# A change to a kernel

A Trainium2 kernel in raw Bass. Each change is traced through the code before it is run; then its result is given, and at the end why.

## The inputs

From the reference program:

~~~python
D_MODEL = 1024
BATCH = 1
SEQ = 256
DEPTH = 1
HEAD_DIM = 128
HEADS_PER_GROUP = 4
ATTN_GROUPS = ((128, 1), (512, 4), (2048, 16))
N_ATTN_GROUPS = len(ATTN_GROUPS)
ATTN_HEADS = HEADS_PER_GROUP * N_ATTN_GROUPS
ATTN_QK_WIDTH = ATTN_HEADS * HEAD_DIM
ATTN_OUT_WIDTH = HEADS_PER_GROUP * HEAD_DIM
BLOCK = 128
ROPE_THETA = 500000.0
ROPE_DIM = HEAD_DIM // 4
SSM_WIDTH = 512
SSM_GROUP = 16
SSM_GROUPS = SSM_WIDTH // SSM_GROUP
SSM_STATE = 64
DT_MIN = 0.001
DT_MAX = 0.1
D_FF = -(-8 * D_MODEL // (3 * 256)) * 256
PLE_DIM = 256
EPS = 1e-6
IN_WIDTH = 3 * ATTN_QK_WIDTH + SSM_WIDTH + 2 * D_MODEL
DEPTH_2 = 2
GRID_W = 64
CTX_LEN = 256
N_MIXERS = 4
Q_BLOCK = 128
ROPE_THETA_2 = 10000.0
NORM_EPS = 1e-6
CONV_WIDTH = 31
CONV_PAD = CONV_WIDTH // 2
GQA_HEADS = 16
GQA_KV_HEADS = 4
GQA_GROUP = GQA_HEADS // GQA_KV_HEADS
GQA_HEAD_DIM = D_MODEL // GQA_HEADS
POOL_WINDOWS = (2, 4, 8, 16)
POOL_GROUP = D_MODEL // len(POOL_WINDOWS)
MLA_HEADS = 16
MLA_NOPE = 64
MLA_V = 64
def setup_inputs(seed=0):
    out = dict(first_inputs(seed))
    for name, value in second_inputs(seed + 1).items():
        if name != "x":
            out[name + "_2"] = value
    return out
def setup_inputs(seed=0):
    import zlib
    import numpy as np
    out = dict(_drawn_inputs(seed))
    spreads = {}
    factors = {'g_mix': 3.822,
     'a_re': 8.0,
     'a_im': 3.353,
     'log_dt': 3.443,
     'b_re': 4.783,
     'b_im': 4.719,
     'c_re': 4.659,
     'c_im': 4.687,
     'ctx_2': 4.027,
     'norm1_g_2': 5.177,
     'conv_b_dw_2': 8.0,
     'conv_ln_g_2': 5.015,
     'conv_ln_b_2': 8.0,
     'gqa_q_norm_2': 8.0,
     'gqa_k_norm_2': 8.0}
    for name, (base, spread) in spreads.items():
        noise = np.random.default_rng([zlib.crc32(name.encode()), seed]).standard_normal(out[name].shape)
        drawn = base * np.exp(spread * noise) if base else spread * noise
        out[name] = __import__('jax').numpy.asarray(drawn.astype(out[name].dtype))
    for name, factor in factors.items():
        out[name] = (out[name] * factor).astype(out[name].dtype)
    return out
~~~

## The kernel

This version passes the check below. Parts that the changes do not touch are left out, as marked.

~~~python
from contextlib import ExitStack
import numpy as np
import concourse.bass as bass
from concourse import mybir
ALU = mybir.AluOpType
ACT = mybir.ActivationFunctionType
F32 = mybir.dt.float32
F32R = mybir.dt.float32r
I32 = mybir.dt.int32
AX_X = mybir.AxisListType.X
P = 128
TR = 8
# ... lines 13 to 48 left out
U0, V0, Q0, K0, GATE0 = 0, 2, 8, 14, 20
K_HEADS = [0, 4, 8, 1, 5, 9, 2, 6, 10, 3, 7, 11]
ATT0 = 17
# ... lines 52 to 86 left out
def program(nc, I, out):
    ctx = ExitStack()
    with ctx:
# ... lines 90 to 253 left out
        rot_done = sem("rot_done")
        roped = sem("roped")
# ... lines 256 to 323 left out
        def in_col(l):
            if l < V0:
                return 3 * QKW + 256 * l
            if l < Q0:
                return 2 * QKW + 256 * (l - V0)
            if l < GATE0:
                return 256 * (l - Q0)
            return 3 * QKW + SSMW + 256 * (l - GATE0)
# ... lines 332 to 365 left out
        def _(sync):
# ... lines 367 to 388 left out
            for name, _ in PHASES:
# ... lines 390 to 406 left out
                if name == "out":
                    sync.wait_ge(s_used, TR)
                    sync.wait_ge(roped, 12)
# ... lines 410 to 582 left out
        def _(act):
# ... lines 584 to 626 left out
                    act.wait_ge(pt_done, n - 1)
                act.activation(pr[:, n % 2, 0:w], sm[:, 0:w], ACT.Exp, bias=stat[:, n:n + 1],
                               accum_out=stat[:, 8 + n:9 + n]).then_inc(exp_done, 1)
            def attention_pt(n):
                act.wait_ge(pt_done, n + 1)
                if n >= 1:
                    act.wait_ge(o_done, n)
                for kt in range(1 + n % 2):
                    c = act.activation(pt[:, 384 * kt:384 * kt + 384], pb[2 + kt][:, 0:384], ACT.Copy)
                c.then_inc(pt_ready, 1)
            def attention_out(n):
                c0 = 2048 + 256 * (n // 2) + 128 * (n % 2)
                act.wait_ge(o_done, n + 1)
                act.activation(ahi[:, c0:c0 + 128], pb[6][:, 0:128], ACT.Copy).then_inc(ohi_ready, 1)
            def attention_early(n):
                if 0 <= n - 4 < TR:
                    attention_out(n - 4)
                if 0 <= n - 1 < TR:
                    attention_exp(n - 1)
            def attention_late(n):
                if 0 <= n - 2 < TR:
                    attention_pt(n - 2)
            def chunk_inputs(j):
                act.wait_ge(evac["in"], 2)
                u4 = ssm_u.rearrange("p (c j) k -> p c j k", c=4)
                for s in range(4):
                    act.activation(u4[32 * s:32 * s + 32, :, j, :],
                                   u_s[32 * j:32 * j + 32, :, :].rearrange("p c (k s) -> p c k s", s=4)[:, :, :, s],
                                   ACT.Copy).then_inc(u4_ready, 1)
            def wv_copies(c):
                act.wait_ge(ba_turned, c + 1)
                if c >= 1:
                    act.wait_ge(bu_done, c)
                for s in range(2):
                    i = act.activation(wv[:, s, :, :], pb[2 + 2 * s][:, :].rearrange("p (j w) -> p j w", j=4), ACT.Copy)
                i.then_inc(wv_ready, 1)
            def gelu(pair):
                act.wait_ge(y_done, 2 * pair + 2)
                if pair == 1:
                    act.activation(ymove, pb[6][:, :], ACT.Gelu_apprx_tanh).then_inc(gelu_ready, 1)
                    return
                for j in range(4):
                    for r in range(4):
                        act.activation(u_s[32 * j:32 * j + 32, 0:2, :].rearrange("p c (k r) -> p c k r", r=4)[:, :, :, r],
                                       pb[6][32 * r:32 * r + 32, :].rearrange("p (c j k) -> p c j k", c=2, j=4)[:, :, j, :],
                                       ACT.Gelu_apprx_tanh).then_inc(gelu_ready, 1)
            def yhi(c):
                act.wait_ge(gelu_ready, 16)
                if c >= 2:
                    act.wait_ge(y_moved, 256)
                act.activation(y_tokens(ahi, c), y_source(c), ACT.Copy).then_inc(yhi_ready, 1)
            def mod_rows(n):
                if n in MOD_COLLECT:
                    act.wait_ge(mod_summed, MOD_COLLECT.index(n) + 1)
                else:
                    act.wait_ge(modraw_used, KD * (n + 1))
                if n >= 2:
                    act.wait_ge(mod_turned, n - 1)
                act.activation(mw1[:, n % 2, :], pb[MOD_BANK[n]][:, 0:256], ACT.Copy).then_inc(modrow_ready, 1)
            for l in range(28):
                p = Pos(l, l)
                attention_early(l - ATT0)
                ahead(p)
                bank = pb[l % 2][:, :].rearrange("p (a t) -> p a t", a=2)
                act.wait_ge(block_done, p.b + 1)
                if l < V0:
                    act.activation(u_s[:, 2 * l:2 * l + 2, :], bank, ACT.Copy).then_inc(evac["in"], 1)
                    if l == 1:
                        rotary_sines()
                elif l < Q0:
                    act.activation(v_s[:, :, 256 * (l - V0):256 * (l - V0) + 256], bank, ACT.Copy)\
                       .then_inc(evac["in"], 1)
                elif l < K0:
                    act.activation(q_s[:, 2 * (l - Q0):2 * (l - Q0) + 2, :], bank, ACT.Copy).then_inc(evac["in"], 1)
                elif l < GATE0:
                    act.activation(k_s[:, 2 * (l - K0):2 * (l - K0) + 2, :], bank, ACT.Copy).then_inc(evac["in"], 1)
                else:
                    if l == GATE0:
                        act.wait_ge(y_done, NBATCH)
                    act.activation(gates[:, 2 * (l - GATE0):2 * (l - GATE0) + 2, :], bank, ACT.Tanh, scale=0.5)\
# ... lines 707 to 716 stand in the diff
                attention_late(l - ATT0)
            ph[0] = "glu"
            def after_glu(l):
                p = Pos(FIRST["glu"] + l, l)
                ahead(p)
                if l % 2:
                    act.wait_ge(block_done, p.b + 1)
                    if l == 3:
                        act.wait_ge(evac["glu"], 2)
                    for s in range(2):
                        act.activation(glus[:, 512 * s:512 * s + 512], pb[(4 if l == 1 else 0) + s][:, :],
                                       ACT.Sigmoid).then_inc(gsig_ready, 1)
            for l in range(4):
                attention_early(28 - ATT0 + l)
                after_glu(l)
                attention_late(28 - ATT0 + l)
            def mix_hi(j):
                for n in (2 * j, 2 * j + 1):
                    act.wait_ge(mix_ready, n + 1)
                    act.activation(ahi[:, 512 * n:512 * n + 512], mix[:, 512 * n:512 * n + 512], ACT.Copy)\
                       .then_inc(mixhi_ready, 1)
            ph[0] = "attnproj"
            ahead(Pos(FIRST["attnproj"], 0))
            mix_hi(0)
            mix_hi(1)
            ahead(Pos(FIRST["attnproj"] + 1, 1))
            ph[0] = "out"
            each_block(act, "out", but_last("out"))
            squares(act, 1, lambda u: [(evac["out"], u + 1)])
            std(act, 1)
            last_ahead("out")
            hi_parts(act, 1)
            ph[0] = "ffn"
            def act_ffn(p):
                ahead(p)
                if p.least % 2 == 0:
                    act.wait_ge(block_done, p.b + 1)
                    if p.least >= 4:
                        act.wait_ge(evac["ffn"], p.l - 2)
                    act.activation(sg1[:, p.least // 2 % 2, :], pb[p.k][:, :], ACT.Sigmoid).then_inc(sig_ready, 1)
            def hidden_hi(l, base, total, w, h, at, l_static):
                if l_static + 2 >= total:
                    return
                s = (l_static + 2) % 4
                if l_static + 2 >= 4:
                    act.wait_ge(block_done, base + l - 1)
                act.activation(ahi[:, at + w * s:at + w * s + w], h[:, bass.ds(w * (l + 2), w)], ACT.Copy)\
                   .then_inc(hhi_ready, 1)
            def act_ffn_last(p):
                if p.least == 20:
                    for l in (-2, -1):
                        act.wait_ge(evac["ffn"], 2 * (l + 3))
                        hidden_hi(l, FIRST["down"], 11, 512, hid1, 2048, l)
                act_ffn(p)
            each_block(act, "ffn", act_ffn_last)
            ph[0] = "down"
            def act_down(p):
                hidden_hi(p.l, FIRST["down"], 11, 512, hid1, 2048, p.least)
                but_last("down")(p)
                if p.least in (2, 8):
                    mod_rows(p.least // 8)
            act.wait_ge(evac["ffn"], 22)
            each_block(act, "down", act_down, roll=False)
            act.wait_ge(p_landed, 16)
            act.activation(ahi[:, 3584:4096], pin, ACT.Copy).then_inc(phi_ready, 1)
            for u in range(4):
                act.wait_ge(evac["down"], u + 1)
                act.activation(ahi[:, 512 * u:512 * u + 512].rearrange("p (a t) -> p a t", a=2),
                               X[:, 0, 2 * u:2 * u + 2, :], ACT.Copy).then_inc(xhi_ready, 1)
            last_ahead("down")
            ph[0] = "ple"
            for l in range(5):
                p = Pos(FIRST["ple"] + l, l)
                but_last("ple")(p)
                act.wait_ge(block_done, p.b + 1)
                if l == 0:
                    for s in range(4):
                        c = act.activation(plep[:, 512 * s:512 * s + 512], pb[s][:, :], ACT.Copy)
                    c.then_inc(plep_ready, 1)
                else:
# ... lines 797 to 981 left out
        def _(dve):
# ... lines 983 to 1128 left out
                link(dve.tensor_copy(d4, mag4[:, 4 * c:4 * c + 4].unsqueeze(2).broadcast_to([P, 4, NCHUNK])))
                dve.memset(d4[:, :, 0:1], 0.0)
                dve.wait_ge(tab_ready, 2)
                if c >= 1:
                    dve.wait_ge(h_ready, c)
                dve.wait_ge(bu_done, c + 1)
                dve.tensor_tensor(x1, v, cb, ALU.mult)
                dve.tensor_tensor(x2, v, sbb, ALU.mult).then_inc(bu_used, 1)
                dve.wait_ge(bu_used, c + 1)
                dve.tensor_tensor(p1[:, 0:256], p1[:, 0:256], p2[:, 256:512], ALU.add)
                dve.tensor_tensor(p1[:, 256:512], p1[:, 256:512], p2[:, 0:256], ALU.subtract).then_inc(w_ready, 1)
                dve.wait_ge(w_ready, c + 1)
                for s in range(2):
                    i = dve.tensor_tensor_scan(g_s[:, 256 * s:256 * s + 256], decay[:, :], p1[:, 256 * s:256 * s + 256],
                                               0.0, ALU.mult, ALU.add)
                i.then_inc(g_ready, 1)
            def toeplitz(c):
                dve.wait_ge(toep_done, c + 1)
                if c >= 1:
                    dve.wait_ge(y_done, c)
                for j in range(4):
                    i = dve.scalar_tensor_tensor(toep[:, j, :], C["ident"], C["dskip"][:, 4 * c + j:4 * c + j + 1],
                                                 pb[2][:, P * j:P * j + P], ALU.mult, ALU.add)
                i.then_inc(toep_ready, 1)
            def rotate(n):
                t = q_s if n < 6 else k_s
                m = n % 6
                part = t[0:32, 2 * m:2 * m + 2, :]
                cb = rope[0:32, 0, :].unsqueeze(1).broadcast_to([32, 2, T1])
                sbb = rope[0:32, 1, :].unsqueeze(1).broadcast_to([32, 2, T1])
                if n == 0:
                    dve.wait_ge(sin_out, 4)
                dve.wait_ge(rot_done, n + 1)
                dve.tensor_tensor(rotb, pb[3][0:32, :].rearrange("p (a t) -> p a t", a=2), sbb, ALU.mult)
                link(dve.tensor_tensor(part, part, cb, ALU.mult))
                dve.tensor_tensor(part, part, rotb, ALU.add).then_inc(roped, 1)
            def attention_max(n):
                w = 384 if n % 2 == 0 else 768
                dve.wait_ge(s_done, n + 1)
                if n == 0:
                    dve.wait_ge(mask_landed, 16)
                    dve.wait_ge(ca_ready, NBATCH)
                    dve.wait_ge(bu_done, NBATCH)
                if n >= 1:
                    dve.wait_ge(exp_done, n)
                for kt in range(1 + n % 2):
                    mk = (mask0 if n % 2 == 0 else mask1)[:, 384 * kt:384 * kt + 384]
                    i = dve.scalar_tensor_tensor(sm[:, 384 * kt:384 * kt + 384], pb[4 + kt][:, 0:384],
                                                 HD ** -0.5, mk, ALU.mult, ALU.add)
                i.then_inc(s_used, 1)
                dve.wait_ge(s_used, n + 1)
                link(dve.reduce_max(stat[:, 24:25], sm[:, 0:w], AX_X))
                dve.tensor_scalar(stat[:, n:n + 1], stat[:, 24:25], -1.0, None, ALU.mult).then_inc(nmax_ready, 1)
            def attention_scale(n):
                w = 384 if n % 2 == 0 else 768
                dve.wait_ge(exp_done, n + 1)
                link(dve.reciprocal(stat[:, 25:26], stat[:, 8 + n:9 + n]))
                dve.tensor_scalar(pr[:, n % 2, 0:w], pr[:, n % 2, 0:w], stat[:, 25:26], None, ALU.mult)\
                   .then_inc(pn_ready, 1)
            def attention_lo(n):
                c0 = 2048 + 256 * (n // 2) + 128 * (n % 2)
                dve.wait_ge(ohi_ready, n + 1)
                dve.tensor_tensor(alo[:, c0:c0 + 128], pb[6][:, 0:128], ahi[:, c0:c0 + 128].bitcast(F32),
                                  ALU.subtract).then_inc(olo_ready, 1)
            def attention(n):
                if 0 <= n - 4 < TR:
                    attention_lo(n - 4)
                if 0 <= n - 1 < TR:
                    attention_max(n - 1)
                    attention_scale(n - 1)
            def store_mods(layer, turned, m0, n_m, bank):
                dve.wait_ge(mod_turned, turned)
                bias = C["bmod"][:, MODS * layer + 8 * m0:MODS * layer + 8 * (m0 + n_m)]\
                    .rearrange("p (m g n) -> p m g n", m=n_m, n=2)
                for n in range(2):
                    i = dve.tensor_tensor(
                        mods[:, layer, 8 * m0:8 * (m0 + n_m), :].rearrange("p (a n) s -> p a n s", n=2)[:, :, n, :]
                        .rearrange("p (m g) s -> p m g s", m=n_m),
                        pb[bank][:, 256 + 16 * m0:256 + 16 * (m0 + n_m)]
                        .rearrange("p (m n g s) -> p m n g s", m=n_m, n=2, g=4)[:, :, n, :, :],
# ... lines 1209 to 1217 stand in the diff
                    dve.wait_ge(ssm_landed, 32)
                if l in (3, 6, 11):
                    output_powers(l // 4, 3, 5)
                if l in (4, 7, 12):
                    output_powers(l // 5, 5, 8)
# ... lines 1223 to 1231 stand in the diff
                for s in range(2):
                    n = 2 * j + s
                    t = glut[:, 512 * n:512 * n + 512]
                    dve.wait_ge(gsig_ready, n + 1)
                    dve.tensor_tensor(t, glus[:, 512 * s:512 * s + 512], pb[(0 if j == 0 else 2) + s][:, :], ALU.mult)\
                       .then_inc(evac["glu"], 1)
                    dve.wait_ge(gate_ready, 8)
                    dve.wait_ge(evac["glu"], n + 1)
                    i = dve.tensor_tensor(t, t, area(GATES + 2048 + 512 * n, 512), ALU.mult)
                return i
            for l in range(4):
                attention(28 - ATT0 + l)
                ahead(Pos(FIRST["glu"] + l, l))
                if l % 2:
                    link(glu_half(l // 2))
            ph[0] = "attnproj"
            def mix_lo(j):
                dve.wait_ge(mixhi_ready, j + 1)
                dve.tensor_tensor(alo[:, 512 * j:512 * j + 512], mix[:, 512 * j:512 * j + 512],
                                  ahi[:, 512 * j:512 * j + 512].bitcast(F32), ALU.subtract).then_inc(mixlo_ready, 1)
            for l in range(2):
                p = Pos(FIRST["attnproj"] + l, l)
                if l == 0:
                    ahead(p)
                dve.wait_ge(block_done, p.b + 1)
                for s in range(2):
                    n = 2 * l + s
                    m = mix[:, 512 * n:512 * n + 512]
                    link(dve.tensor_tensor(m, pb[4 + n][:, :], area(GATES + 512 * n, 512), ALU.mult))
                    dve.tensor_tensor(m, m, glut[:, 512 * n:512 * n + 512], ALU.add).then_inc(mix_ready, 1)
                mix_lo(2 * l)
                mix_lo(2 * l + 1)
            ahead(Pos(FIRST["attnproj"] + 1, 1))
            ph[0] = "out"
            def wait_bank(name, u, count):
                if u < count - 1:
                    dve.wait_ge(bank_done, {"down": 0, "ff2a": 3, "ff2b": 10}[name] + u + 1)
                else:
                    dve.wait_ge(block_done, FIRST[name] + COUNT[name])
            def but_last(phase):
                def body(p):
                    if p.least < COUNT[phase] - 1:
                        ahead(p)
                return body
            def last_ahead(phase):
                ahead(Pos(FIRST[phase] + COUNT[phase] - 1, COUNT[phase] - 1))
            def add_to_x(name, p, bank):
                dve.wait_ge(block_done, p.b + 1)
                xu = X[:, 0, 2 * p.l:2 * p.l + 2, :]
                dve.tensor_tensor(xu, xu, bank[:, :].rearrange("p (a t) -> p a t", a=2), ALU.add)\
                   .then_inc(evac[name], 1)
                but_last(name)(p)
            def mod_on_dve(g):
                n, c = divmod(g, KD)
                dve.wait_ge(modraw1_landed[g % 4], 16 * (g // 4 + 1))
                dve.wait_ge(modraw_used, g)
                if n == 9 and c == 0:
                    dve.wait_ge(mod_summed, 5)
                for s in range(2):
                    a = area(MOD_SUM[n] + D * s, D)
                    w = scc[:, 2 * c + s:2 * c + s + 1]
                    if c == 0:
                        i = dve.tensor_scalar(a, modraw1[g % 4], w, None, ALU.mult)
                    else:
                        i = dve.scalar_tensor_tensor(a, modraw1[g % 4], w, a, ALU.mult, ALU.add)
                i.then_inc(modraw_used, 1)
            each_block(dve, "out", lambda p: add_to_x("out", p, pb[4 + p.l]))
            norm_gain(1, C["gffn"])
            last_ahead("out")
            ph[0] = "ffn"
            def dve_ffn(p):
                if p.least % 2 == 0:
                    ahead(p)
                    return
                r = p.least // 2 % 2
                dve.wait_ge(sig_ready, p.h + 1)
                dve.tensor_tensor(tg1[:, r, :], sg1[:, r, :], pb[(p.k + 3) % 4][:, :], ALU.mult).then_inc(th_ready, 1)
                dve.wait_ge(th_ready, p.h + 1)
                dve.wait_ge(block_done, p.b + 1)
                dve.tensor_tensor(hid1[:, bass.ds(512 * p.h, 512)], tg1[:, r, :], pb[p.k][:, :], ALU.mult)\
# ... lines 1312 to 1640 left out
        def _(pool):
# ... lines 1642 to 1747 left out
            for n in range(8):
                pool.wait_ge(evac["in"], GATE0 + n + 1)
# ... lines 1750 to 1800 left out
        def _(pe):
# ... lines 1802 to 1862 left out
            def mod_collect(n):
                pe.wait_ge(modraw_used, KD * (n + 1))
                for s in range(2):
                    for q in range(4):
                        x0 = MOD_SUM[n] + D * s + 256 * q
                        mm = pe.matmul(pb[MOD_BANK[n]][32 * q:32 * q + 32, 0:256], pickrow[:, 1 - s:33 - s],
                                       area(x0, 256), start=(s == 0), stop=(s == 1))
                mm.then_inc(mod_summed, 1)
            def mod_turn(n):
                pe.wait_ge(modrow_ready, n + 1)
                pick = C["ident"].rearrange("p (g w) -> p g w", g=4)[:, :, 0:2]
                for h in range(2):
                    x0 = 256 + 16 * MOD_ROW[n][1] + 8 * h
                    mm = pe.matmul(pb[TURN_BANK[n]][:, x0:x0 + 8], mw1[:, n % 2, P * h:P * h + P], pick,
                                   start=True, stop=True)
                mm.then_inc(mod_turned, 1)
            pe.wait_ge(cst_landed, 16)
            sums(pe, 0)
            spread(pe, 0)
            def ssm_turn(c):
                pe.wait_ge(ba_ready, c + 1)
                if c >= 1:
                    pe.wait_ge(toep_ready, c)
                for s in range(2):
                    for j in range(4):
                        mm = pe.transpose(pb[2 + 2 * s][:, P * j:P * j + P],
                                          ba[:, s, j, :, :].rearrange("p t w -> p (t w)"), C["ident"])
                mm.then_inc(ba_turned, 1)
            def ssm_bu(c):
                pe.wait_ge(wv_ready, c + 1)
                if c == 0:
                    pe.wait_ge(u4_ready, 16)
                if c >= 1:
                    pe.wait_ge(bu_used, c)
                for s in range(2):
                    for j in range(4):
                        x0 = 256 * s + NCHUNK * j
                        mm = pe.matmul(pb[5][:, x0:x0 + NCHUNK], wv[:, s, j, :], ssm_u[:, 4 * c + j, :],
                                       start=True, stop=True)
                mm.then_inc(bu_done, 1)
            def ssm_toeplitz(c):
                pe.wait_ge(ca_ready, c + 1)
                if c == 0:
                    pe.wait_ge(zero_ready, 1)
                for j in range(4):
                    for s in range(2):
                        for q in range(4):
                            mm = pe.matmul(pb[2][32 * q:32 * q + 32, P * j:P * j + P], bs[:, s, 4 * c + j, :],
                                           ca[c % 2][:, s, j, 3 - q:7 - q, :].rearrange("p t w -> p (t w)"),
                                           start=(s == 0), stop=(s == 1))
                mm.then_inc(toep_done, 1)
            def ssm_y(c):
                pe.wait_ge(toep_ready, c + 1)
                pe.wait_ge(h_ready, c + 1)
                if c >= 2:
                    pe.wait_ge(gelu_ready, 16)
                for j in range(4):
                    y = pb[6][:, 256 * (c % 2) + NCHUNK * j:256 * (c % 2) + NCHUNK * (j + 1)]
                    pe.matmul(y, toep[:, j, :], ssm_u[:, 4 * c + j, :], start=True, stop=False)
                    for s in range(2):
                        mm = pe.matmul(y, ca[c % 2][:, s, j, 4:8, :].rearrange("p t w -> p (t w)"), h_s[:, s, j, :],
                                       start=False, stop=(s == 1))
                mm.then_inc(y_done, 1)
            def rotation(n):
                t, m = (q_s if n < 6 else k_s), n % 6
                pe.wait_ge(evac["in"], Q0 + n + 1)
                if n >= 1:
                    pe.wait_ge(roped, n)
                pe.matmul(pb[3][0:32, :], C["rotg"][0:32, 0:32], t[0:32, 2 * m:2 * m + 2, :],
                          start=True, stop=True).then_inc(rot_done, 1)
            def scores(n):
                h, qt = n // 2, n % 2
                if qt == 0:
                    pe.wait_ge(roped, (8, 9, 11, 12)[h])
                if n >= 1:
                    pe.wait_ge(s_used, n)
                for kt in range(1 + qt):
                    for g in range(NG):
                        mm = pe.matmul(pb[4 + kt][:, P * g:P * g + P], q_s[:, NHG * g + h, P * qt:P * qt + P],
                                       k_s[:, K_HEADS.index(NHG * g + h), P * kt:P * kt + P], start=True, stop=True)
# ... lines 1943 to 1948 stand in the diff
                    for g in range(NG):
                        x0 = 384 * kt + P * g
                        mm = pe.transpose(pb[2 + kt][:, P * g:P * g + P], pr[:, n % 2, x0:x0 + P], C["ident"])
                mm.then_inc(pt_done, 1)
            def weigh(n):
                h, qt = n // 2, n % 2
                pe.wait_ge(pt_ready, n + 1)
                if n == 0:
                    pe.wait_ge(evac["in"], GATE0)
                    pe.wait_ge(gelu_ready, 17)
                if n >= 1:
                    pe.wait_ge(olo_ready, n)
                for kt in range(1 + qt):
                    for g in range(NG):
                        mm = pe.matmul(pb[6][:, 0:128], v_s[:, kt, P * (NHG * g + h):P * (NHG * g + h) + P],
                                       pt[:, 384 * kt + P * g:384 * kt + P * g + P],
                                       start=(kt == 0 and g == 0), stop=(kt == qt and g == NG - 1))
                mm.then_inc(o_done, 1)
            def attention(n):
                if 0 <= n < TR:
                    scores(n)
                if 0 <= n - 2 < TR:
                    turn_probs(n - 2)
                if 0 <= n - 3 < TR:
                    weigh(n - 3)
            for l in range(28):
                p = Pos(l, l)
                if l >= 2:
                    pe.wait_ge(evac["in"], l - 1)
                if V0 <= l < Q0:
                    token_block(p, T1, 2)
                else:
                    feature_block(p, KD, lambda m: half(l % 2, m), 0, T1,
# ... lines 1982 to 1994 stand in the diff
            for l in range(4):
                if l == 0:
                    pe.wait_ge(evac["in"], 28)
                if l == 1:
                    pe.wait_ge(s_used, TR)
                if l == 2:
                    pe.wait_ge(pt_ready, TR)
                if l == 3:
                    pe.wait_ge(evac["glu"], 2)
                b0 = (0, 4, 2, 0)[l]
                feature_block(Pos(FIRST["glu"] + l, l), 4, lambda m: half(b0 + m // 2, m % 2), 3072, T1)
                attention(28 - ATT0 + l)
            pe.wait_ge(olo_ready, TR)
            for l in range(2):
                feature_block(Pos(FIRST["attnproj"] + l, l), 4, lambda m: half(4 + 2 * l + m // 2, m % 2), 2048, T1)
            for l in range(4):
                feature_block(Pos(FIRST["out"] + l, l), KD, lambda m: half(4 + l, m), 0, T1,
                              (lambda c: pe.wait_ge(mixlo_ready, c // 2 + 1)) if l == 0 else None)
            sums(pe, 1)
            spread(pe, 1)
            def pe_ffn(p):
                if p.least >= 4:
                    pe.wait_ge(evac["ffn"], 2 * p.h - 2)
                feature_block(p, KD, lambda m: half(p.k, m), 0, T1,
                              (lambda c: wait_norm(pe, 1, c)) if p.least == 0 else None)
            each_block(pe, "ffn", pe_ffn)
            for l in range(11):
                pe.wait_ge(hlo_ready, l + 1)
                row_block(Pos(FIRST["down"] + l, l), 2048, T1, l == 10, 4)
                if l == 1:
                    pe.wait_ge(evac["ffn"], 22)
                if l in (1, 7):
                    mod_collect(l // 7)
                if l in (3, 9):
                    mod_turn(l // 9)
            pe.wait_ge(plo_ready, 1)
            pe.wait_ge(mod_ready, 1)
            for l in range(5):
                p = Pos(FIRST["ple"] + l, l)
                if l == 0:
                    feature_block(p, 2, lambda m: half(m // 2, m % 2), 3584, T1)
                else:
                    feature_block(p, KD, lambda m: half(3 + l, m), 0, T1,
                                  (lambda c: pe.wait_ge(xlo_ready, c // 2 + 1)) if l == 1 else None)
                if l == 2:
                    pe.wait_ge(plep_ready, 1)
                    for u in range(4):
                        pe.wait_ge(ctx_squares, u + 1)
                        quad_sums(pe, pb[1][:, 256:320], flat(SQ_AT[3], u), 64, u == 0, u == 3).then_inc(ctx_summed, 1)
            pe.wait_ge(ctx_rstd, 1)
            spread_quads(pe, pb[2][:, 256:512], rstd[:, 256:320], 64).then_inc(ctx_spread, 1)
            sums(pe, 2)
            for u in range(4):
                pe.wait_ge(fin_sq, u + 1)
                quad_sums(pe, pb[1][:, 0:64], fin_q[:, 2 * u:2 * u + 2, :].rearrange("p c t -> p (c t)"), 64, u == 0, u == 3)\
                    .then_inc(fin_summed, 1)
            mod_pieces(16, 4)
            pe.wait_ge(rstd_ready, ROOT[3])
            spread_quads(pe, pb[2][:, 0:256], rstd[:, 64:128], 64).then_inc(spread_done, 1)
            pe.wait_ge(fin_rstd, 1)
            spread_quads(pe, pb[4][:, 0:256], rstd[:, 0:64], 64).then_inc(fin_spread, 1)
            def pw1_block(l):
                p = Pos(FIRST["pw1"] + l, l)
                if l == 2:
                    pe.wait_ge(fin_done, 1)
                if l >= 3:
                    pe.wait_ge(u_ready, 2 * ((l - 3) // 2 + 1))
                if l == 5:
                    pe.wait_ge(conv_out, 2)
                feature_block(p, KD, lambda m: pb[pw1_bank(l) + m][:, :], 0, 512,
                              (lambda c: wait_norm(pe, 3, c)) if l == 0 else None)
            def convolve(c):
                r, m = c // 2 % 2, c % 2
                pe.wait_ge(taps_landed[c % 4], 16 * (c // 4 + 1))
                if m == 0:
                    pe.wait_ge(shifted_landed[r], 256 * (c // 4 + 1))
                if c in (0, 2):
                    pe.wait_ge(u_ready, 4 + c)
                if c >= 2:
                    pe.wait_ge(conv_out, c - 1)
# ... lines 2075 to 2370 left out
~~~

## The check

Each version is built for the chip and then run in the instruction-level simulator with its race detector on. The run must end, and the outputs must be finite and agree with the reference within bounds. A version can fail by a data race, a semaphore race, a deadlock, NaN or inf, wrong values, a read of memory that it has not written, or a refusal by the build. The simulator fills memory that was never written with NaN and refuses most reads of bytes that still belong to an earlier tile. The race detector takes semaphore waits and drains, with what follows from them, as order. Queue order serves between TensorE's matmuls and transposes, except in the row-tile case below; on another engine it does not order a compute instruction's write after an earlier compute instruction's read, whatever the distance. It also counts as data races, when nothing orders them, two engines on one PSUM bank and 32-partition quadrant, reads included; two matmuls from different row tiles of one tiling mode into one bank and quadrant; and two Pool instructions in which different Q7 cores both read or both write the same 16 partitions, the cores being counted from each operand's start partition. A wait on an engine's compute instruction covers its earlier compute instructions. Most reads of SBUF or PSUM bytes last written under another tensor's name are refused, padding included.

## Change 1, to the kernel above

~~~diff
--- before.py
+++ after.py
@@ -707,10 +707,10 @@
                        .then_inc(evac["in"], 1)
                 if l in (2, 3, 4, 5):
                     chunk_inputs(l - 2)
-                if l in (6, 9, 12, 15):
+                if l in (6, 10, 13, 16):
                     wv_copies((l - 6) // 3)
-                if l in (13, 19):
-                    gelu((l - 13) // 6)
+                if l in (14, 20):
+                    gelu((l - 14) // 6)
                 if l in (24, 26):
                     for c in (l - 24, l - 23):
                         yhi(c)
@@ -1209,9 +1209,11 @@
                         bias[:, :, :, n].unsqueeze(3).broadcast_to([P, n_m, 4, 2]), ALU.add)
                 i.then_inc(mod_ready, 1)
             for l in range(2, 28):
-                if Q0 <= l - 1 < GATE0:
+                if Q0 <= l - 1 < GATE0 and l < ATT0:
                     rotate(l - 1 - Q0)
                 attention(l - ATT0)
+                if Q0 <= l - 1 < GATE0 and l >= ATT0:
+                    rotate(l - 1 - Q0)
                 ahead(Pos(l, l))
                 if l == 3:
                     dve.wait_ge(z_ready, 1)
@@ -1223,9 +1225,9 @@
                 if l == 22:
                     link(dve.memset(pickrow, 0.0))
                     link(dve.memset(pickrow[:, 1:2], 1.0))
-                if l in (7, 10, 13, 16):
+                if l in (7, 11, 14, 17):
                     ssm_in((l - 7) // 3)
-                if l in (8, 11, 14, 17):
+                if l in (8, 12, 15, 18):
                     toeplitz((l - 8) // 3)
             ph[0] = "glu"
             def glu_half(j):
@@ -1943,6 +1945,8 @@
                 mm.then_inc(s_done, 1)
             def turn_probs(n):
                 pe.wait_ge(pn_ready, n + 1)
+                if n == 1:
+                    pe.wait_ge(roped, 12)
                 if n >= 1:
                     pe.wait_ge(pt_ready, n)
                 for kt in range(1 + n % 2):
@@ -1982,13 +1986,13 @@
                                   (lambda c: wait_norm(pe, 0, c)) if l == 0 else None)
                 if Q0 <= l - 1 < GATE0:
                     rotation(l - 1 - Q0)
-                if l in (10, 13, 16, 19):
+                if l in (10, 14, 17, 20):
                     ssm_y((l - 10) // 3)
-                if l in (6, 9, 12, 15):
+                if l in (6, 10, 13, 16):
                     ssm_turn((l - 6) // 3)
-                if l in (7, 10, 13, 16):
+                if l in (7, 11, 14, 17):
                     ssm_bu((l - 7) // 3)
-                if l in (8, 11, 14, 17):
+                if l in (8, 12, 15, 18):
                     ssm_toeplitz((l - 8) // 3)
                 attention(l - ATT0)
             pe.wait_ge(ylo_ready, 4)
~~~

### Trace

1. The hunks, in order.
 - ACT: `wv_copies` moves to l 6, 10, 13, 16; `gelu` to 14, 20.
 - DVE: for l >= ATT0 = 17, `rotate(l-9)` follows `attention(l-17)`. It touches pb[3], `rotb`, q_s/k_s and `roped`.
 - DVE: `ssm_in` moves to 7, 11, 14, 17 and `toeplitz` to 8, 12, 15, 18.
 - PE: `turn_probs(1)` gains `wait_ge(roped, 12)`.
 - PE: `ssm_y` moves to 10, 14, 17, 20; `ssm_turn` to 6, 10, 13, 16; `ssm_bu` to 7, 11, 14, 17; `ssm_toeplitz` to 8, 12, 15, 18. Banks 2, 4, 5, 6.

2. Indices. (10-6)//3, (13-6)//3, (16-6)//3 give 1, 2, 3. Offsets 7, 8 and 10 give the same, for example (20-10)//3 = 3. `gelu` gives 0 and (20-14)//6 = 1. Every batch runs once, in order, with no call repeated.

3. Batch 1 as the first moved trip. PE l=10: `ssm_y(0)` needs toep_ready 1 (DVE l=8) and h_ready 1; `ssm_turn(1)` needs ba_ready 2 and toep_ready 1. ACT l=10: `wv_copies(1)` needs ba_turned 2 and bu_done 1 (PE l=7). PE l=11: `ssm_bu(1)` needs wv_ready 2 and bu_used 1 (DVE l=7). DVE l=11: `ssm_in(1)` needs bu_done 2. PE l=12 builds toep 2, and DVE l=12 takes it after y_done 1. No wait points forward. `ssm_in(1)` now falls between `output_powers(2, 3, 5)` and `output_powers(2, 5, 8)`; the body of `output_powers` is left out, so shared scratch there cannot be traced.

4. Middle trip, batches 2 and 1. PE l=14 runs `ssm_y(1)`, needing toep_ready 2 (DVE l=12). ACT l=14 runs `gelu(0)` on y_done 2, giving gelu_ready 16. PE l=17 runs `ssm_y(2)`, which needs that 16 before overwriting the first half of bank 6. PE l=15 needs evac 14, which ACT l=14 posts before gelu; there is no cycle.

5. Batch 3 and the start of attention. PE l=16 turns into banks 2 and 4, and ACT l=16 copies them. PE l=17 in program order: `rotation(8)` (roped 8, evac 17), `ssm_y(2)`, `ssm_bu(3)` with wv_ready 4, then `scores(0)` writing bank 4. Does scores overwrite bank 4 while ACT still reads? The wv_ready 4 wait precedes it, so ACT's reads are finished. Bank 5: `ssm_in(3)` reads it on DVE l=17; `scores(1)` on PE l=18 waits s_used 1 from DVE l=18, later in the same queue, so that read is covered.

6. Bank 2 is the sharper question. `toeplitz(3)` now reads pb[2] on DVE l=18, after `attention_scale(0)` has posted pn_ready 1 there. `turn_probs(0)` writes pb[2] on PE l=19 on pn_ready 1, which no longer covers that read. `ssm_y(3)`, whose toep_ready 4 formerly came first, is now at l=20. `rotation(10)` waits roped 10, posted by `rotate(9)` before `toeplitz(3)`, so that does not help either. But `attention(2)` on PE runs `scores(2)` before `turn_probs(0)`, with `pe.wait_ge(s_used, n)`, n = 2. The second s_used comes from `attention_max(1)` on DVE l=19, after `toeplitz(3)` in the queue. The wait covers the earlier read, so the overwrite is ordered. The Trainium skill on PSUM makes two engines on one bank and quadrant a collision; this wait separates them.

7. Does that wait complete? `attention_max(1)` needs s_done 2 from `scores(1)` on PE l=18, after `ssm_toeplitz(3)`, and exp_done 1 from ACT l=18. `toeplitz(3)` needs toep_done 4 from PE l=18 and y_done 3 from PE l=17. All producers lie earlier.

8. Bank 3. `rotation(11)` writes pb[3][0:32] on PE l=20; `rotate(11)` reads it on DVE l=20, now after `attention(3)`. `scores(3)` waits s_used 3, which now precedes rotate(11), so the old cover is lost. The added roped 12 restores it before `turn_probs(1)` writes pb[3]. ACT reads pb[3] only after pt_done 2.

9. Can roped 12 deadlock? On DVE l=20 `attention(3)` runs max(2) (s_done 3, PE l=19; exp_done 2) and scale(2) (exp_done 3, ACT l=20 early, needing nmax 3 and pt_done 1 from PE l=19). Then `rotate(11)` needs rot_done 12, posted on PE l=20 before `turn_probs(1)`. None of these depends on turn_probs(1). Middle case: `rotate(9)` at l=18 feeds `rotation(10)` at l=19. `scores` thresholds 8, 9, 11, 12 fall at l=17, 19, 21, 23, when `rotate` has finished 8, 10, 12, 12; all are reachable.

10. Bank 6 at l=20. PE: `ssm_y(3)` needs toep_ready 4 (DVE l=18), h_ready 4 and gelu_ready 16. ACT at l=20: block_done 21, then y_done 4 at GATE0, then `gelu(1)` giving gelu_ready 17, then `attention_pt(1)` needing pt_done 2 and o_done 1. `weigh(0)` on PE needs pt_ready 1 (ACT l=19), evac 20 and gelu_ready 17 before writing pb[6]. ACT's gelu precedes its o_done wait, so it resolves. Bank 6 passes in order through y, gelu and weigh.

11. Overlays. `ssm_y(3)` now reads `toep`, `ca[1]`, `h_s` and `ssm_u` after `turn_probs(0)`, while ACT may write `pt` at l=19. Formerly pt_done 1 covered those reads. A shared address between `pt` and those buffers would be a race; the allocation lines are left out. The printed code shows no overlap. The gates carry their own `wait_ge(y_done, NBATCH)`, still effective. `sm` and `pr` keep their ca_ready and bu_done gates on DVE l=18.

12. DVE scratch. `rotb` rewritten by `rotate(n+1)` follows rot_done n+2, whose PE producer waited roped n+1, so the earlier read is ordered. The placement of attention before rotate alters no shared printed operand.

13. Weighing: the riskiest new access is `turn_probs(0)` overwriting pb[2] behind `toeplitz(3)`, closed by `pe.wait_ge(s_used, n)` in `scores(2)`; pb[3] is closed by the new roped 12 wait. No cycle appears. The remaining risk is the unprinted overlay of `pt`, which would appear as a data race, and the split of `output_powers`. The forecast is a pass.

Verdict before the run: it passes the check (chance of passing: 66 in 100).

### Result

The version passed the check. It also gave the right result on a Trainium2 chip.

## Why change 1 passed

A near version failed with a data race:

~~~text
PsumBankConflict: PSUM bank conflict (core 0): PE WRITE(bank3) and the earlier DVE READ(bank3) both use PSUM bank 3, partitions 0-31, and nothing orders them: the earlier instruction is DVE instruction #281 and engine PE is only synchronized with DVE instructions through #276.
Prior Instruction I-2708 : DVE TensorTensor wait:S[rot_done]>=12 out=[dt.float32@X_set+3200:[[4096, 32], [1, 512]]] in=[dt.float32@bank3_set:[[512, 32], [1, 512]], dt.float32@rope_set+256:[[512, 32], [0, 2], [1, 256]]] op=AluOpType.mult 
[cut]
~~~

From that version to this one:

~~~diff
--- before.py
+++ after.py
@@ -1946,4 +1946,6 @@
             def turn_probs(n):
                 pe.wait_ge(pn_ready, n + 1)
+                if n == 1:
+                    pe.wait_ge(roped, 12)
                 if n >= 1:
                     pe.wait_ge(pt_ready, n)
~~~

The delicate place is PSUM bank 3. In `rotate(11)` DVE reads `pb[3][0:32, :]`, and `turn_probs(1)` on PE transposes into `pb[2 + kt]`, so into banks 2 and 3. Both belong to l = 20.

In the kernel before the change, `rotate(11)` preceded `attention(3)` on DVE. The `s_used` 3 that `scores(3)` awaits was then posted after the bank-3 read, and it covered `turn_probs(1)` behind it. The change puts `attention(3)` first, so `s_used` 3 no longer covers that read. `pn_ready` 2 comes from l = 19 and does not cover it either. The new `if n == 1: pe.wait_ge(roped, 12)` does, because `roped` 12 is posted by the last instruction of `rotate(11)`.

The near version lacks only that wait. Its message names the DVE read of bank 3 waiting `rot_done` >= 12, which is `rotate(11)`. The PE write is not named in the printed part and is likely a transpose of `turn_probs(1)`. The numbers fit: from the instruction posting `s_used` 3, likely #276, four more compute instructions lead to the read at #281.

The deciding rule is the checker's: two engines on one bank and quadrant need an order. The Trainium skill's PSUM page makes such accesses at the same time a hardware error too; no chip run of the near version is shown. The wait cannot hang, since `rotate(11)` needs nothing from `turn_probs(1)`.

The trace in hindsight. The forecast was right. Step 8 decided it: it saw `s_used` 3 lose its cover over `rotate(11)` and closed bank 3 with `roped` 12. Step 9 showed that the wait completes.

Step 4 is false in "evac 14, which ACT l=14 posts before gelu": each l posts once from l = 0, so ACT l = 13 posts the fourteenth. Its conclusion of no cycle stands.

Steps 3 and 11 left open the scratch of `output_powers` and the addresses of `pt`, both in left-out lines. The pass shows no race or wrong value there in the simulator, and the chip run gave the right result.

To carry over. When one engine's calls are reordered, check which semaphore posts formerly came after each PSUM read and served as its release. A post that now precedes the read no longer protects the bank from the next writer, as with `s_used` and bank 3 here.
